# Hybrid windowed attention and gated recurrence block with squared-ReLU feed-forward layer

A Trainium2 kernel in Tile, and a series of changes to it. Each change is traced through the code, then its result is given.

The kernel normalises 16 meta rows and 1024 token rows, transposes them on TensorE into eight hi/lo pairs `u`, and forms most of its fp32 products from three matmuls on split operands. A loop over `b` fills `u` piece by piece and projects keys, values, the first queries and the first recurrence input; `scores` and `attend` then run per head pair while `next_fill` slips most of the remaining projections in at lower priority. Gates, decay and a `tensor_tensor_scan` make the recurrence, after which the output projection and the feed-forward products follow. Most SBUF tiles come from tags of the `slab` pool with fixed slot counts (`bufs`), and PSUM banks from four tags of two. Tile adds the waits for data and for slots; `behind` and `chained` add order edges on top of them.

## The inputs

The reference program's inputs, by name, type and shape:

~~~text
x: float32 [1, 1024, 1024]
meta_tokens: float32 [16, 1024]
g_pre_mix: float32 [1, 1024]
w_in: float32 [1, 1024, 1792]
conv_w: float32 [1, 4, 512]
conv_b: float32 [1, 512]
w_a: float32 [1, 8, 64, 64]
b_a: float32 [1, 512]
w_x: float32 [1, 8, 64, 64]
b_x: float32 [1, 512]
lru_lambda: float32 [1, 512]
attn_sinks: float32 [1, 8]
w_out: float32 [1, 1024, 1024]
g_post_mix: float32 [1, 1024]
g_pre_ffn: float32 [1, 1024]
w_ff1: float32 [1, 1024, 4096]
w_ff2: float32 [1, 4096, 1024]
g_post_ffn: float32 [1, 1024]
~~~

## The kernel

This version passes the check below. Parts that the changes do not touch are left out, as marked.

~~~python
import math
from contextlib import ExitStack, contextmanager
import concourse.bass as bass
import concourse.tile as tile
from concourse import mybir
from concourse.masks import make_identity
from concourse._compat import with_exitstack
F32 = mybir.dt.float32
F32R = mybir.dt.float32r
AF = mybir.ActivationFunctionType
ALU = mybir.AluOpType
PSUM = bass.MemoryType.PSUM
DRAM = bass.MemoryType.DRAM
P = 128
D = 1024
KC = D // P
T = 1024
NMETA = 16
TT = T + NMETA
HD = 64
NPAIR = 4
NLRU = 4
DFF = 4096
NFF = DFF // P
EPS = 1e-6
NEG = -1e30
FILL_LAG = 1000
Q_COL, K_COL, V_COL, X_COL, Y_COL = 0, 512, 640, 768, 1280
# ... lines 29 to 35 left out
):
# ... lines 37 to 39 left out
    const = ctx.enter_context(tc.tile_pool(name="const", bufs=1))
    small = ctx.enter_context(tc.tile_pool(name="small", bufs=4))
    slab = ctx.enter_context(tc.tile_pool(name="slab", bufs=1))
    ps = ctx.enter_context(tc.tile_pool(name="ps", bufs=2, space=PSUM))
    dpool = ctx.enter_context(tc.tile_pool(name="dpool", bufs=1, space=DRAM))
    bufs = {"raw": 2, "ws": 4, "a": 16, "b": 17, "c": 8, "d": 4, "e": 2}
    uid = [0]
    def slot(tag, shape, dt=F32):
        uid[0] += 1
        return slab.tile(shape, dt, tag=tag, name=f"{tag}{uid[0]}", bufs=bufs[tag])
    def pair(tag, shape):
        return slot(tag, shape, F32R), slot(tag, shape, F32R)
    def bank(tag, shape=(P, 512)):
        uid[0] += 1
        return ps.tile(list(shape), F32, tag=tag, name=f"ps_{tag}{uid[0]}")
    def f32(ap):
        return ap.bitcast(F32)
    @contextmanager
    def deferred(n):
        tc.cur_priority += n
        yield
        tc.cur_priority -= n
    last_lut = [None]
    def lut(*args, **kwargs):
        ins = nc.scalar.activation(*args, **kwargs).ins
        if last_lut[0] is not None:
            tc.add_manual_dep(
                ins, last_lut[0],
                mybir.DependencyInfo(
                    mybir.DependencyClass.NoSync, mybir.DependencyReason.DATA
                ),
                reason="lut",
            )
        last_lut[0] = ins.name
        return ins
    def split(hi, lo, src, eng=None):
        if eng is None:
            nc.scalar.copy(hi, src)
        else:
            eng.tensor_copy(hi, src)
        low = nc.vector.tensor_tensor(lo, src, f32(hi), op=ALU.subtract).ins
        mark[0] = low.name
        return low
    mark = [None]
    def behind(name, *inss):
        for ins in inss:
            tc.add_manual_dep(
                ins, name,
                mybir.DependencyInfo(
                    mybir.DependencyClass.NoSync, mybir.DependencyReason.DATA
                ),
                reason="order",
            )
    def split_scaled(hi, lo, src, scale):
        high = nc.scalar.activation(hi, src, AF.Copy, scale=scale).ins
        low = nc.vector.scalar_tensor_tensor(
            lo, src, scale, f32(hi), op0=ALU.mult, op1=ALU.subtract
        ).ins
        return high, low
    def mm3(dst, lhs, rhs, start, stop):
        (lh, ll), (rh, rl) = lhs, rhs
        nc.tensor.matmul(dst, lh, rh, start=start, stop=False, skip_group_check=True)
        nc.tensor.matmul(dst, lh, rl, start=False, stop=False, skip_group_check=True)
        last_mm[0] = nc.tensor.matmul(
            dst, ll, rh, start=False, stop=stop, skip_group_check=True
        ).ins.name
    last_mm = [None]
    ident = const.tile([P, P], F32, name="ident")
    make_identity(nc, ident)
    meta_t = slot("d", [NMETA, D])
    nc.sync.dma_start(meta_t, meta_tokens)
    xt = []
    def load_x(i):
        t_ = slot("c", [P, D])
        nc.sync.dma_start(t_, x[i * P : (i + 1) * P, :])
        xt.append(t_)
    load_x(0)
    load_x(1)
    g_r = const.tile([16, P], F32, name="g_r")
    nc.sync.dma_start(g_r[0:8, :], g_pre_mix.rearrange("o (k p) -> (o k) p", p=P))
    nc.sync.dma_start(g_r[8:16, :], g_pre_ffn.rearrange("o (k p) -> (o k) p", p=P))
    gcol = const.tile([P, 16], F32, name="gcol")
    pg = bank("o")
    nc.tensor.transpose(pg[:, :16], g_r, ident[:16, :16])
    nc.vector.tensor_copy(gcol, pg[:, :16])
    g_mix_col, g_ffn_col = gcol[:, 0:8], gcol[:, 8:16]
    half_pow = const.tile([P, 1], F32, name="half_pow")
    nc.gpsimd.memset(half_pow, -0.5)
    def rstd_of(ssq_parts, n=P):
        ms = small.tile([P, 1], F32, name="ms", tag="ms")
        if len(ssq_parts) == 1:
            nc.gpsimd.tensor_scalar(ms[:n], ssq_parts[0], EPS, None, op0=ALU.add)
        else:
            nc.vector.scalar_tensor_tensor(
                ms[:n], ssq_parts[0], EPS, ssq_parts[1], op0=ALU.add, op1=ALU.add
            )
        rs = small.tile([P, 1], F32, name="rs", tag="rs")
        last_pow[0] = nc.gpsimd.tensor_tensor(
            rs[:n], ms[:n], half_pow[:n], op=ALU.pow
        ).ins.name
        return rs[:n]
    last_pow = [None]
    eps_col = const.tile([P, 1], F32, name="eps_col")
    def load_root(ins):
        nc.gpsimd.memset(eps_col, EPS)
        root = small.tile([P, 1], F32, name="root", tag="root")
        behind(ins.name, lut(root, eps_col, AF.Sqrt))
    def root_rstd(ssq, bias, n=P):
        sd = small.tile([P, 1], F32, name="sd", tag="sd")
        lut(sd[:n], ssq, AF.Sqrt, bias=bias)
        rs = small.tile([P, 1], F32, name="rs", tag="rs")
        nc.vector.reciprocal(rs[:n], sd[:n])
        return rs[:n]
    def load_cols(cols, tag="ws"):
        raw = slot("raw", [P, KC, P])
        o = 0
        for c0, n in cols:
            w, lo = c0
            nc.sync.dma_start(
                raw[:, :, o : o + n],
                w[:, lo : lo + n].rearrange("(k p) c -> p k c", p=P),
            )
            o += n
        hi, lo_ = pair(tag, [P, KC, P])
        split(hi, lo_, raw)
        return hi, lo_
    def w_q(j):
        return load_cols(
            [((w_in, Q_COL + HD * j), HD), ((w_in, Q_COL + HD * (j + 4)), HD)]
        )
    def w_x_chunk(c):
        return load_cols([((w_in, X_COL + P * c), P)])
    def w_y_chunk(c):
        return load_cols([((w_in, Y_COL + P * c), P)])
    u = [pair("a", [P, TT]) for _ in range(KC)]
    RMS_SC = 1.0 / math.sqrt(D)
    def norm_rows(src, n, link=False):
        xn = slot("d", [P, D])
        ssq = small.tile([P, 1], F32, name="ssq", tag="ssq")
        ins = nc.scalar.activation(
            xn[:n], src, AF.Square, scale=RMS_SC, accum_out=ssq[:n]
        ).ins
        if link:
            chained(0, ins)
        rs = rstd_of([ssq[:n]], n)
        ins = nc.vector.tensor_scalar(xn[:n], src, rs, None, op0=ALU.mult).ins
        if link:
            chained(1, ins)
        return xn
    def project(w, pieces, sink):
        wh, wl = w
        for t0, n in pieces:
            acc = bank("acc")
            for kc in range(KC):
                uh, ul = u[kc]
                mm3(
                    acc[:, :n], (wh[:, kc, :], wl[:, kc, :]),
                    (uh[:, t0 : t0 + n], ul[:, t0 : t0 + n]),
                    kc == 0, kc == KC - 1,
                )
            sink(acc[:, :n], t0, n)
    def part(acc, w, piece, k, last=2):
        t0, n = piece
        for kc in range(KC):
            last_mm[0] = nc.tensor.matmul(
                acc[:, :n], w[k // 2][:, kc, :], u[kc][k % 2][:, t0 : t0 + n],
                start=k == 0 and kc == 0, stop=k == last and kc == KC - 1,
                skip_group_check=True,
            ).ins.name
    ALL = [(0, 272), (272, 256), (528, 256), (784, 256)]
    REAL2 = [(16, 512), (528, 512)]
    khh = [slot("b", [P, T], F32R) for _ in range(2)]
    kl = [slot("b", [P, T], F32R) for _ in range(2)]
    HALF = (slice(0, HD), slice(HD, P))
    for h in range(2):
        nc.gpsimd.memset(f32(kl[h][HALF[1 - h]]), 0.0)
    zeros = slot("ws", [P, 512], F32R)
    nc.vector.memset(f32(zeros), 0.0)
    vm = const.tile([P, 2, P], F32R, name="vm")
    flip = [0]
    idle = bank("acc")
    def load(n, cols, after=None):
        for _ in range(n):
            ins = nc.tensor.matmul(
                idle[:, :cols], zeros[:, :P], zeros[:, :cols], start=True, stop=True,
                skip_group_check=True,
            ).ins
            if after:
                behind(after, ins)
        return ins.name
    load(7, 512)
    load(6, 256)
    def normed(b):
        rows = [(meta_t, NMETA)] if b == 0 else []
        rows += [(xt[2 * b], P), (xt[2 * b + 1], P)]
        return [(norm_rows(s[:m], m), m) for s, m in rows]
    last = [None, None]
    def chained(e, ins):
        if last[e] is not None:
            behind(last[e], ins)
        last[e] = ins.name
    def high_w(raw, tag="ws"):
        hi, lo = pair(tag, [P, KC, P])
        chained(0, nc.scalar.copy(hi, raw).ins)
        return hi, lo
    def low_w(w, raw):
        chained(1, nc.vector.tensor_tensor(w[1], raw, f32(w[0]), op=ALU.subtract).ins)
    def transposed(b, xn, after=None):
        t0, n = ALL[b]
        for kc in range(KC):
            flip[0] += 1
            pt = bank(("pt", "o", "s")[flip[0] % 3])
            o = 0
            for s, m in xn:
                ins = nc.tensor.transpose(
                    pt[:, o : o + m], s[:m, kc * P : (kc + 1) * P], ident[:m, :m]
                )
                if after:
                    behind(after, ins.ins)
                o += m
            uh, ul = u[kc]
            high = split_scaled(
                uh[:, t0 : t0 + n], ul[:, t0 : t0 + n], pt[:, :n],
                g_mix_col[:, kc : kc + 1],
            )
            if b == 0:
                chained(0, high[0])
                chained(1, high[1])
    def fetch(cols, tag="raw"):
        raw = slot(tag, [P, KC, P])
        o = 0
        for lo, n in cols:
            nc.sync.dma_start(
                raw[:, :, o : o + n],
                w_in[:, lo : lo + n].rearrange("(k p) c -> p k c", p=P),
            )
            o += n
        return raw
    def split_w(raw, tag="ws"):
        hi, lo_ = pair(tag, [P, KC, P])
        split(hi, lo_, raw)
        return hi, lo_
    xn = normed(0)
    rk = fetch([(K_COL, P)])
    rv = fetch([(V_COL, P)])
    rq = fetch([(Q_COL, HD), (Q_COL + 4 * HD, HD)], "e")
    load_x(2)
    load_x(3)
    rx = fetch([(X_COL, P)], "e")
    for i in range(4, 8):
        load_x(i)
    wk = high_w(rk, "b")
    transposed(0, xn)
    low_w(wk, rk)
    wv = high_w(rv, "b")
    low_w(wv, rv)
    wq = high_w(rq)
    low_w(wq, rq)
    km = slot("e", [P, 4, 2 * P], F32R)
    nc.gpsimd.memset(f32(km[:, 0:2, 0 : P - NMETA]), 0.0)
    nc.gpsimd.memset(f32(km[:, 2:4, :]), 0.0)
    nsink = const.tile([P, 8], F32, name="nsink")
    nc.sync.dma_start(nsink, attn_sinks[0].partition_broadcast(P))
    prm_r = slot("d", [8, 512])
    nc.sync.dma_start(prm_r[0:4, :], conv_w[0])
    for i, src in ((4, conv_b), (7, lru_lambda)):
        nc.sync.dma_start(prm_r[i : i + 1, :], src)
    for i, src in enumerate((b_a, b_x)):
        for s in range(2):
            nc.sync.dma_start(
                prm_r[5 + s : 6 + s, :].rearrange("o (c t k) -> t o c k", t=2, k=HD)[i ^ s],
                src.rearrange("o (c t k) -> t o c k", t=2, k=HD)[s],
            )
    vk = [slot("b", [P, 8, P], F32R) for _ in range(2)]
    vt = slot("c", [P, TT])
    def high_k(hh, src):
        return [nc.scalar.copy(hh[h][HALF[h]], src[HALF[h]]).ins for h in range(2)]
    def low_k(hh, lo, src):
        return [
            nc.vector.tensor_tensor(
                lo[h][HALF[h]], src[HALF[h]], f32(hh[h][HALF[h]]), op=ALU.subtract
            ).ins
            for h in range(2)
        ]
    def sink_k(acc, t0, n):
        o = NMETA if t0 == 0 else 0
        c = slice(t0 + o - NMETA, t0 - NMETA + n)
        parts = [([khh[0][:, c], khh[1][:, c]], [kl[0][:, c], kl[1][:, c]], acc[:, o:])]
        if o:
            m, mk = slice(0, NMETA + P), slice(P - NMETA, 2 * P)
            parts.append(
                ([km[:, 0, mk], km[:, 1, mk]], [km[:, 2, mk], km[:, 3, mk]], acc[:, m])
            )
        ops = [[], []]
        for hh, lo, src in parts:
            ops[0] += high_k(hh, src)
        for hh, lo, src in parts:
            ops[1] += low_k(hh, lo, src)
        if o:
            for e in range(2):
                for ins in ops[e]:
                    chained(e, ins)
    def sink_v(acc, t0, n):
        ins = nc.scalar.copy(vt[:, t0 : t0 + n], acc).ins
        if t0 == 0:
            chained(0, ins)
    def new_q():
        q = pair("b", [P, T])
        def sink_q(acc, t0, n):
            c = slice(t0 - NMETA, t0 - NMETA + n)
            for h in range(2):
                r = HALF[h]
                nc.scalar.activation(q[h][r, c], acc[r], AF.Copy, scale=-(HD ** -0.5))
            for h in range(2):
                r, o = HALF[h], HALF[1 - h]
                nc.vector.scalar_tensor_tensor(
                    q[h][o, c], acc[r], -(HD ** -0.5), f32(q[h][r, c]),
                    op0=ALU.mult, op1=ALU.subtract,
                )
        return q, sink_q
    def new_x(tag="d"):
        xr = slot(tag, [P, TT])
        def sink_x(acc, t0, n):
            nc.scalar.copy(xr[:, t0 : t0 + n], acc)
        return xr, sink_x
    done = [None, None]
    q0, sink_q0 = new_q()
    xr0, sink_x0 = new_x("c")
    for b in range(4):
        if b:
            transposed(b, xn if b == 1 else normed(b), done[b])
        piece = ALL[b]
        if b == 0:
            acc = [bank("acc"), bank("acc")]
            for a, w in zip(acc, (wk, wv)):
                part(a, w, piece, 0)
                part(a, w, piece, 1)
            xn = [(norm_rows(xt[2], P, True), P)]
            xn.append((norm_rows(xt[3], P, True), P))
            part(acc[0], wk, piece, 2)
            sink_k(acc[0][:, : piece[1]], *piece)
            part(acc[1], wv, piece, 2)
            sink_v(acc[1][:, : piece[1]], *piece)
            wx = high_w(rx)
            low_w(wx, rx)
            for w, (t0, n), sink, tag in (
                (wq, (16, 256), sink_q0, "o"), (wx, piece, sink_x0, "acc"),
            ):
                acc = bank(tag)
                for k in range(3):
                    part(acc, w, (t0, n), k)
                sink(acc[:, :n], t0, n)
            done.append(last_mm[0])
            continue
        if b == 2:
            continue
        if b == 3:
            piece = REAL2[1]
        for w, sink in ((wk, sink_k), (wv, sink_v), (wq, sink_q0), (wx, sink_x0)):
            project(w, [piece], sink)
            if w is wv:
                done.append(last_mm[0])
    for h in range(2):
        r, o, m = HALF[h], HALF[1 - h], slice(P - NMETA, 2 * P)
        nc.gpsimd.dma_start(f32(khh[h][o]), f32(khh[h][r]))
        nc.gpsimd.dma_start(f32(km[o, h, m]), f32(km[r, h, m]))
    prm = const.tile([P, NLRU, 8], F32, name="prm")
    pp = bank("o")
    for c in range(NLRU):
        nc.tensor.transpose(
            pp[:, c * 8 : (c + 1) * 8], prm_r[:, c * P : (c + 1) * P], ident[:8, :8]
        )
    nc.vector.tensor_copy(prm.rearrange("p a b -> p (a b)"), pp[:, :32])
    nc.vector.tensor_scalar(nsink, nsink, -1.0, None, op0=ALU.mult)
    above = const.tile([P, P], F32, name="above")
    nc.gpsimd.memset(above, 1.0)
    nc.gpsimd.affine_select(
        out=above, in_=above, pattern=[[1, P]], compare_op=ALU.is_gt, fill=0.0, base=0,
        channel_multiplier=-1,
    )
    above_i = above.bitcast(mybir.dt.int32)
    far = const.tile([P, P - NMETA], F32, name="far")
    nc.gpsimd.memset(far, -NEG)
    lam = prm[:, :, 7]
    sm = [const.tile([P, NLRU], F32, name=f"sm{i}") for i in range(5)]
    base_e = const.tile([P, NLRU], F32, name="base_e")
# ... lines 426 to 440 left out
    m8sp = const.tile([P, NLRU], F32, name="m8sp")
    m4sp = const.tile([P, NLRU], F32, name="m4sp")
    nc.vector.tensor_scalar(m8sp, sv, -8.0, None, op0=ALU.mult)
    nc.vector.tensor_scalar(m4sp, sv, -4.0, None, op0=ALU.mult)
    def put_v(dst, src):
        for h in range(2):
            hi, lo = dst[h][..., HALF[h]], dst[h][..., HALF[1 - h]]
            split(hi, lo, src[..., HALF[h]])
    vmt = const.tile([P, P], F32, name="vmt")
# ... lines 450 to 461 left out
    def at_pair(cp):
        for half in range(2):
            at[half][cp] = pair("b", [P, 2, 512])
    def scores(j, half, q):
        sn = slot("c", [P, 2, 4, P + 1])
        negm = small.tile([P, 2, 4], F32, name="negm", tag="negm")
        den = small.tile([P, 2, 4], F32, name="den", tag="den")
        rden = small.tile([P, 2, 4], F32, name="rden", tag="rden")
        for h in range(2):
            nc.gpsimd.tensor_copy(
                sn[:, h, :, P], nsink[:, j + 4 * h : j + 4 * h + 1].to_broadcast([P, 4])
            )
        for h in range(2):
            for bp in range(2):
                sp_ = bank("s", (P, 2, 256))
                def qk(dst, b, hi, lo):
                    c = slice(b * P, (b + 1) * P)
                    nc.tensor.matmul(
                        dst, q[h][:, c], hi, start=True, stop=False,
                        skip_group_check=True,
                    )
                    nc.tensor.matmul(
                        dst, q[h][:, c], lo, start=False, stop=True,
                        skip_group_check=True,
                    )
                for i in range(2):
                    b = 4 * half + 2 * bp + i
                    if b == 0:
                        qk(sp_[:, i, :], b, km[:, h, :], km[:, 2 + h, :])
                    else:
                        c = slice((b - 1) * P, (b + 1) * P)
                        qk(sp_[:, i, :], b, khh[h][:, c], kl[h][:, c])
                s_ = sn[:, h, 2 * bp : 2 * bp + 2, 0:P]
                nc.scalar.copy(s_, sp_[:, :, P:256])
                nc.vector.copy_predicated(
                    s_, above_i.rearrange("p (a b) -> p a b", a=1).to_broadcast([P, 2, P]),
                    sp_[:, :, 0:P],
                )
                if half == 0 and bp == 0:
                    w = slice(0, P - NMETA)
                    nc.vector.copy_predicated(sn[:, h, 0, w], above_i[:, w], far)
            nc.vector.tensor_reduce(
                negm[:, h, :], sn[:, h], axis=mybir.AxisListType.X, op=ALU.min
            )
            for k in range(4):
                lut(
                    sn[:, h, k, :], sn[:, h, k, :], AF.Exp, scale=-1.0,
                    bias=negm[:, h, k : k + 1], accum_out=den[:, h, k : k + 1],
                )
            nc.vector.reciprocal(rden[:, h, :], den[:, h, :])
# ... lines 512 to 516 left out
    def attend(j, half, sn):
# ... lines 518 to 533 left out
        for h in range(2):
            po = bank("o")
            def av(kb, oc, n, pc, first, last):
                v = vm[:, h, :] if kb == 0 else vk[h][:, kb - 1, :]
                for k, p_ in enumerate(pp[h]):
                    nc.tensor.matmul(
                        po[:, oc : oc + n], v, p_[:, pc : pc + n],
                        start=first and k == 0, stop=last and k == 1,
                        skip_group_check=True,
                    )
# ... lines 544 to 553 left out
        split(ah[:, j % 2, :], al[:, j % 2, :], flat[:, 0:512])
    xc = [None] * NLRU
    def conv(c, xr, tag="d"):
        y = slot(tag, [P, TT])
        nc.vector.tensor_scalar(
            y, xr, prm[:, c, 3:4], prm[:, c, 4:5], op0=ALU.mult, op1=ALU.add
        )
        for k in (2, 1, 0):
            s = 3 - k
            nc.vector.scalar_tensor_tensor(
                y[:, s:], xr[:, : TT - s], prm[:, c, k : k + 1], y[:, s:],
                op0=ALU.mult, op1=ALU.add,
            )
        xc[c] = y
    ys, y_copies = [None] * NLRU, {}
    def fill_q(j):
        def run(w):
            q, sink = new_q()
            project(w, REAL2, sink)
            qs[j] = q
        return run
    def fill_x(c):
        def run(w):
            xr, sink = new_x()
            project(w, ALL, sink)
            conv(c, xr, "b" if c == 3 else "d")
        return run
    def fill_y(c):
        def run(w):
            y = slot("b" if c in (1, 2) else "d", [P, T])
            def sink(acc, t0, n):
                ins = nc.vector.tensor_copy(y[:, t0 - NMETA : t0 - NMETA + n], acc).ins
                y_copies.setdefault(c, ins.name)
            project(w, REAL2, sink)
            ys[c] = y
        return run
# ... lines 590 to 592 left out
    for kind, j in (("q", 1), ("x", 1), ("q", 2), ("x", 2), ("q", 3), ("x", 3)):
        if kind == "q":
            fills.append((lambda j=j: w_q(j), fill_q(j)))
        else:
            fills.append((lambda j=j: w_x_chunk(j), fill_x(j)))
    for c in range(NLRU):
        fills.append((lambda c=c: w_y_chunk(c), fill_y(c)))
    loaded = [fills[0][0]()]
    def next_fill():
        i = len(loaded) - 1
        if i + 1 < len(fills):
            loaded.append(fills[i + 1][0]())
        else:
            loaded.append(None)
        fills[i][1](loaded[i])
    prev = None
    for j in range(NPAIR):
        for half in range(2):
            if j % 2 == 0 and half == 0:
                at_pair(j // 2)
            gate_after = last_lut[0]
            sn = scores(j, half, qs[j])
            if True:
                with deferred(FILL_LAG):
                    next_fill()
            if prev is not None:
                attend(*prev)
            prev = (j, half, sn)
    attend(*prev)
    graw = slot("e", [P, NLRU, P])
    for i, w in enumerate((w_a, w_x)):
        for s in range(2):
            nc.sync.dma_start(
                graw[HALF[s], :, HALF[i ^ s]],
                w[0, s::2].rearrange("n c d -> c n d"),
            )
    gw = slot("e", [P, 2, NLRU, P], F32R)
    behind(gate_after, nc.scalar.copy(gw[:, 0], graw).ins)
    nc.vector.tensor_tensor(gw[:, 1], graw, f32(gw[:, 0]), op=ALU.subtract)
    rg = [None] * NLRU
    def gates(c):
        ch, cl = pair("b", [P, TT])
        split(ch, cl, xc[c])
        z = [slot("c", [P, TT]) for _ in range(2)]
        for t0, n in ((0, 348), (348, 348), (696, 344)):
            acc = []
            for s in range(2):
                flip[0] += 1
                acc.append(bank(("s", "pt", "o")[flip[0] % 3]))
            for k, (a, b) in enumerate(((0, ch), (0, cl), (1, ch))):
                for s in range(2):
                    nc.tensor.matmul(
                        acc[s][:, :n], gw[HALF[s], a, c, :], b[HALF[s], t0 : t0 + n],
                        start=k == 0, stop=k == 2, skip_group_check=True,
                    )
            for s in range(2):
                lut(
                    z[s][:, t0 : t0 + n], acc[s][:, :n], AF.Sigmoid,
                    bias=prm[:, c, 5 + s : 6 + s],
                )
        rg[c] = z
    def gather(c):
        z, gi = rg[c], slot("b" if c > 1 else "c", [P, TT])
        first = nc.vector.tensor_copy(gi[HALF[0]], z[0][HALF[1]]).ins
        nc.gpsimd.tensor_copy(z[0][HALF[1]], z[1][HALF[1]])
        nc.vector.tensor_copy(gi[HALF[1]], z[1][HALF[0]])
        nc.vector.tensor_tensor(gi, gi, xc[c], op=ALU.mult)
        rg[c] = z[0], gi
        return first
    av = [None] * NLRU
    def decay(c):
        r = rg[c][0]
        av[c] = slot("b", [P, TT])
        lut(av[c], r, AF.Exp, scale=m8sp[:, c : c + 1])
        lut(r, r, AF.Tanh, scale=m4sp[:, c : c + 1])
    def recur(c):
        r, gi = rg[c]
        lut(r, r, AF.Sqrt, scale=-1.0)
        nc.vector.scalar_tensor_tensor(r, av[c], 1.0, r, op0=ALU.add, op1=ALU.mult)
        nc.vector.tensor_tensor(gi, gi, r, op=ALU.mult)
        nc.vector.tensor_tensor_scan(r, av[c], gi, 0.0, op0=ALU.mult, op1=ALU.add)
    def rec_out(c, half, eng=None):
        o = 512 * half
        y, h = ys[c][:, o : o + 512], rg[c][0]
        nc.vector.tensor_tensor(y, y, h[:, NMETA + o : NMETA + o + 512], op=ALU.mult)
        ah, al = at[half][2 + c // 2]
        split(ah[:, c % 2, :], al[:, c % 2, :], y, eng)
    wo_raw = [None] * KC
    def load_wo(kc, tag):
        raw = slot(tag, [P, D])
        if kc < 4:
            nc.sync.dma_start(raw[0:HD, :], w_out[HD * kc : HD * kc + HD, :])
            o = HD * (kc + 4)
            nc.sync.dma_start(raw[HD:P, :], w_out[o : o + HD, :])
        else:
            nc.sync.dma_start(raw, w_out[P * kc : P * kc + P, :])
        wo_raw[kc] = raw
    wo = [None] * KC
    def split_wo(kc, tag, eng=None):
        wo[kc] = pair(tag, [P, D])
        split(wo[kc][0], wo[kc][1], wo_raw[kc], eng)
    for c in range(NLRU):
        gates(c)
        if c < 2:
            gather(c)
    next_fill()
    for c in (2, 3):
        behind(y_copies[2], gather(c))
    next_fill()
    for cs in ((0, 1), (2, 3)):
        for c in cs:
            decay(c)
        for c in cs:
            recur(c)
        if cs[0] == 0:
# ... lines 708 to 710 left out
            load_wo(3, "raw")
            split_wo(0, "ws", nc.vector)
            for kc in range(1, 4):
                split_wo(kc, "a")
# ... lines 715 to 719 left out
        for c in cs:
            rec_out(c, 0, nc.vector if c == 1 else None)
        for kc in range(4 + cs[0], 6 + cs[0]):
            load_wo(kc, ("d", "raw")[kc % 2])
# ... lines 724 to 730 left out
    t4_dram = dpool.tile([P, 2, 4, 512], F32, name="t4_dram")
    u2f = [[None] * 4 for _ in range(2)]
    def out_mm(t, po, kcs):
        half, o = t // 4, (t % 4) * P
        s = slice(o, o + P)
        for n in range(2):
            c = slice(512 * n, 512 * n + 512)
            for kc in kcs:
                ah, al = at[half][kc // 2]
                mm3(
                    po[n], (ah[:, kc % 2, s], al[:, kc % 2, s]),
                    (wo[kc][0][:, c], wo[kc][1][:, c]), kc == 0, kc == KC - 1,
                )
    def out_banks(t):
        tag = ("pt", "o", "acc", "s", "pt", "acc", "s", "pt")[t]
        return [bank(tag), bank(tag)]
    def out_norm(t, po):
# ... lines 748 to 750 left out
        ssq = [small.tile([P, 1], F32, name=f"sq{n}", tag=f"sq{n}") for n in range(2)]
# ... lines 752 to 764 left out
        ssq2 = small.tile([P, 1], F32, name="ssq", tag="ssq")
# ... lines 766 to 768 left out
        return xr
    def u2_tiles(t, xn):
        half = t // 4
        if u2f[half][0] is None:
# ... lines 773 to 794 left out
    def w1_load(dst, b, p, a0, a1):
        c0 = 256 * p
        nc.sync.dma_start(dst, w1v[b][:, :, c0 + P * a0 : c0 + P * a1])
    def combine(dst, x0, x1, op):
        return nc.vector.tensor_tensor(dst, x0, x1, op=op).ins
    def operand(tiles):
        pairs = []
        for t_ in tiles:
            hi, lo = pair("b", [P, 2, 512])
            split(hi, lo, t_)
            pairs.append((hi, lo))
        return pairs
    def product(acc, w, op, first):
        wh, wl = w
        for kc in range(4):
            hh, ll = op[kc // 2]
            mm3(
                acc, (wh[:, kc, :], wl[:, kc, :]), (hh[:, kc % 2, :], ll[:, kc % 2, :]),
                first and kc == 0, kc == 3,
            )
    LO, HI = slice(0, P), slice(P, 2 * P)
    s_dram = dpool.tile([16, P, 4, 256], F32, name="s_dram")
# ... lines 817 to 840 left out
    def early(b, p0, hl):
        raw = slot("raw", [P, 2, 4, P])
        for k in range(2):
            w1_load(raw[:, k], b, p0 + k, 0, 1)
        split(*hl, raw)
        return {p0 + k: (hl[0][:, k], hl[1][:, k]) for k in range(2)}
    a11_early, a12_early = {}, {}
    def fetch_b(p):
        r1 = slot(("e", "raw")[p % 2], [P, 4, 256])
        nc.sync.dma_start(r1, s_dram[p])
        return r1
    def prep_b(p):
        hi, lo = pair("ws", [P, 4, 256])
        split(hi, lo, raw_b.pop(p))
        return (hi[:, :, HI], lo[:, :, HI]), (hi[:, :, LO], lo[:, :, LO])
    def fetch_c(p):
        r1 = slot(("e", "raw")[third.index(p) % 2], [P, 4, 256])
        w1_load(r1, 1, p, 0, 2)
        return r1
    def prep_c(p):
        r1 = raw_c.pop(p)
        hi, lo = pair("ws", [P, 4, 256])
        split(hi, lo, r1)
        return (hi[:, :, LO], lo[:, :, LO]), (hi[:, :, HI], lo[:, :, HI])
    fb = {k: [None] * 8 for k in ("11", "12", "21", "22")}
    FTAG = {
# ... lines 867 to 869 left out
    def block(k, p):
        q = p // 2
        if fb[k][q] is None:
            fb[k][q] = slot(FTAG[k][q], [P, 2, 512])
        return fb[k][q][:, p % 2, :]
    def activate(k, q):
        t_ = fb[k][q]
        nc.scalar.activation(t_, t_, AF.Relu)
        return nc.scalar.activation(t_, t_, AF.Square).ins
# ... lines 879 to 885 left out
    ESH = [P, 2, 4, P]
    def p1(p, w):
        ya[p] = bank(("acc", "s")[p // 2 % 2])
        product(ya[p], w, b11, True)
        nc.scalar.copy(block("11", p), ya[p])
    def p2(p, w):
        y2 = bank("pt")
        product(y2, w, b21, True)
        nc.vector.tensor_tensor(block("11", p), y2, block("11", p), op=ALU.add)
# ... lines 895 to 918 left out
    def t_sums(c):
        for i in range(2):
            combine(t3[i][:, :, c], u2f[1][2 + i][:, :, c], u2f[1][i][:, :, c], ALU.subtract)
            combine(t2[i][:, :, c], t3[i][:, :, c], u2f[0][i][:, :, c], ALU.add)
            hi, lo = ot2[i]
            split(hi[:, :, c], lo[:, :, c], t2[i][:, :, c])
# ... lines 925 to 938 left out
    def t_rest(k):
        i = k % 2
        if k < 2:
            behind(mark[0], combine(u2f[1][i], u2f[1][i], u2f[0][i], ALU.subtract))
        elif k < 4:
            behind(mark[0], combine(t2[i], u2f[0][2 + i], t2[i], ALU.subtract))
        else:
            hl = pair("a", [P, 2, 512])
            late = mark[0]
            behind(late, split(*hl, t2[i]))
            for n in range(2):
                nc.sync.dma_start(t4_dram[:, n, 2 * i : 2 * i + 2, :], f32(hl[n]))
# ... lines 951 to 970 left out
    def p5(p):
        yb[p] = bank(("pt", "o")[p % 2])
        product(yb[p], wb[p][0], ot1, True)
        nc.vector.tensor_tensor(block("22", p), yb[p], block("21", p), op=ALU.add)
# ... lines 975 to 996 left out
    def product_by_parts(acc, w, op):
        for k, (a, b) in enumerate(((0, 0), (1, 0), (0, 1))):
            for kc in range(4):
                nc.tensor.matmul(
                    acc, w[a][:, kc, :], op[kc // 2][b][:, kc % 2, :],
                    start=k == 0 and kc == 0, stop=k == 2 and kc == 3,
                    skip_group_check=True,
                )
    w2v = w_ff2.rearrange("(q s a p) (b c) -> q a b p s c", s=2, a=2, p=P, b=2)
    ADD, SUB = ALU.add, ALU.subtract
    PLAN = [
# ... lines 1008 to 1015 left out
    LASTW = [
# ... lines 1017 to 1019 left out
    def fetch_2(n):
# ... lines 1021 to 1033 left out
        return raws
    def prep_2(n, tag="ws"):
        i, q = steps[n]
        fx, wx, _ = PLAN[i]
# ... lines 1038 to 1081 left out
    COLS = (slice(0, 512), slice(512, 1024))
    def squares(sq, src, n):
        p_ = small.tile([P, 1], F32, name=f"sq{n}", tag=f"sq{n}")
        nc.scalar.activation(sq, src, AF.Square, scale=RMS_SC, accum_out=p_)
        return p_
    def finish_early(j):
        acc = facc["1", j]
        o = slot("a", [P, D])
        ssq = [squares(o[:, c], acc[:, c], n) for n, c in enumerate(COLS)]
        nc.scalar.activation(ssq[0], ssq[0], AF.Identity, bias=eps_col)
        rs = root_rstd(ssq[1], ssq[0])
        nc.vector.scalar_tensor_tensor(
            o, acc, rs, gffn_b, op0=ALU.mult, op1=ALU.mult
        )
        t = 4 + j
        nc.gpsimd.dma_start(out[t * P : (t + 1) * P, :], o, accum_op=ALU.add)
    halves = {}
    def finish_half(j):
        o = slot("a", [P, D])
        acc, c = facc["0", j], COLS[1]
        ssq = small.tile([P, 1], F32, name=f"late{j}", tag=f"late{j}", bufs=1)
        nc.scalar.activation(
            o[:, c], acc[:, c], AF.Square, scale=RMS_SC, accum_out=ssq
        )
        nc.scalar.activation(ssq, ssq, AF.Identity, bias=eps_col)
        h = None
        if j > 2:
            h = slot("d", [P, D])
            nc.sync.dma_start(h, out[j * P : (j + 1) * P, :])
            behind(w_low[0], combine(o[:, c], acc[:, c], gffn_b[:, c], ALU.mult))
        halves[j] = h, o, ssq
    def finish_late(j, y, parts):
        h, o, ssq = halves[j]
        acc = facc["0", j]
        for k, c in enumerate(parts):
            yield k
            ins = combine(acc[:, c], y[k], acc[:, c], ALU.add)
            if k == 1:
                behind(w_low[0], ins)
            if j < 3:
                w_low[0] = nc.vector.scalar_tensor_tensor(
                    o, acc, root_rstd(squares(o[:, c], acc[:, c], 0), ssq), gffn_b,
                    op0=ALU.mult, op1=ALU.mult,
                ).ins.name
                nc.gpsimd.dma_start(out[j * P : (j + 1) * P, :], o, accum_op=ALU.add)
                continue
            part = small.tile([P, 1], F32, name=f"part{k}", tag=f"part{k}")
            nc.vector.tensor_tensor_reduce(
                out=o[:, c], in0=acc[:, c], in1=acc[:, c], scale=RMS_SC * RMS_SC,
                scalar=ssq, op0=ALU.mult, op1=ALU.add, accum_out=part,
            )
            ssq = part
            if k == 1:
                rs = root_rstd(ssq, 0.0)
            w_low[0] = combine(o[:, c], acc[:, c], gffn_b[:, c], ALU.mult).name
        if j < 3:
            return
        for c, eng in zip(COLS[::-1], (nc.sync, nc.scalar)):
            w_low[0] = nc.vector.scalar_tensor_tensor(
                o[:, c], o[:, c], rs, h[:, c], op0=ALU.mult, op1=ALU.add
            ).ins.name
            eng.dma_start(out[j * P : (j + 1) * P, c], o[:, c])
    written = set()
    def evict(i, j, y, late):
        for half, b, sign in PLAN[i][2]:
            if (half, j) not in facc:
                facc[half, j] = slot("b" if half == "1" else "a", [P, D])
            dst = facc[half, j][:, COLS[b]]
            if (half, j, b) not in written:
                written.add((half, j, b))
                nc.scalar.activation(dst, y, AF.Copy, scale=sign)
            elif sign > 0:
                behind(late, combine(dst, y, dst, ALU.add))
            else:
                behind(late, combine(dst, dst, y, ALU.subtract))
    def step_mm(acc, j, q, ops, cols):
        fh, fl, wh, wl = ops
        c = slice(j * P, (j + 1) * P)
        for s_ in range(2):
            mm3(
                acc, (fh[:, s_, c], fl[:, s_, c]),
                (wh[:, s_, cols], wl[:, s_, cols]),
                q == 0 and s_ == 0, q == 7 and s_ == 1,
            )
    HALVES = (slice(0, 256), slice(256, 512))
    def col_parts(i, j):
        return HALVES if i == 6 and j == 3 else COLS[:1]
    LAST = 3
    EARLY = [(5, 3), (5, 5), (5, 7), (6, 1)]
# ... lines 1171 to 1204 left out
_INS = ['x', 'meta_tokens', 'g_pre_mix', 'w_in', 'conv_w', 'conv_b', 'w_a', 'b_a', 'w_x',
        'b_x', 'lru_lambda', 'attn_sinks', 'w_out', 'g_post_mix', 'g_pre_ffn', 'w_ff1',
        'w_ff2', 'g_post_ffn']
_OUTS = [((1, 1024, 1024), 'float32')]
def kernel(**inputs):
# ... lines 1210 to 1218 left out
    for name in _INS:
        a = _np.ascontiguousarray(inputs[name])
        arrays[f"in_{name}_dram"] = a
        args.append(nc.dram_tensor(f"in_{name}_dram", a.shape, _mybir.dt.from_np(a.dtype), kind="ExternalInput").ap())
    for i, (shape, dtype) in enumerate(_OUTS):
        dt = _mybir.dt.from_np(_np.dtype(dtype))
        args.append(nc.dram_tensor(f"out_{i}_dram", shape, dt, kind="ExternalOutput").ap())
# ... lines 1226 to 1231 left out
~~~

## The check

Each version is built for the chip and then run in the instruction-level simulator with its race detector on. The run must end, and the outputs must be finite and agree with the reference within bounds. A version can fail by a data race (a PSUM bank conflict among them), a semaphore race, a deadlock, NaN or inf, wrong values, a read of memory that it has not written, or a refusal by the build. The simulator fills memory that was never written with NaN and refuses most reads of bytes that still belong to an earlier tile. Tile gives a tile its slot at its first write; tiles of one tag take their slots in the order in which the code first writes them, while other ready work may be reordered; a deadlock over slots is found when the kernel is built.

## Change 1, to the kernel above

~~~diff
--- before.py
+++ after.py
@@ -375,17 +375,15 @@
                 part(a, w, piece, 0)
                 part(a, w, piece, 1)
             xn = [(norm_rows(xt[2], P, True), P)]
-            xn.append((norm_rows(xt[3], P, True), P))
             part(acc[0], wk, piece, 2)
             sink_k(acc[0][:, : piece[1]], *piece)
+            xn.append((norm_rows(xt[3], P, True), P))
             part(acc[1], wv, piece, 2)
             sink_v(acc[1][:, : piece[1]], *piece)
             wx = high_w(rx)
             low_w(wx, rx)
-            for w, (t0, n), sink, tag in (
-                (wq, (16, 256), sink_q0, "o"), (wx, piece, sink_x0, "acc"),
-            ):
-                acc = bank(tag)
+            for w, (t0, n), sink in ((wq, (16, 256), sink_q0), (wx, piece, sink_x0)):
+                acc = bank("acc")
                 for k in range(3):
                     part(acc, w, (t0, n), k)
                 sink(acc[:, :n], t0, n)
~~~

The change moves the `norm_rows` call for `xt[3]` after `sink_k`, and puts the first `wq` accumulator in a bank of tag `acc` instead of `o`. Two things are to be checked: whether the `chained` order that now runs from `sink_k` into `norm_rows` is free of a cycle, and whether the two `acc` banks are released by `sink_k` and `sink_v` before the `wq` and `wx` accumulators need them.

With `link` set, `norm_rows` passes its Square to `chained(0, ins)` and its `tensor_scalar` to `chained(1, ins)`. Chain 0 now runs: Square of `xt[2]`, four `high_k` copies, Square of `xt[3]`, the `sink_v` copy, the `high_w(rx)` copy. Each link names an instruction already traced, so these edges point backwards in the code, as the data edges do. The `xt[3]` tile also needs one of four `d` slots. `prm_r` holds one and the `xt[2]` tile another; the three `normed(0)` tiles are last read by `transposed(0)`, whose results the `wk` matmuls need anyway. No cycle forms.

Tag `acc` has two banks; once the `idle` matmuls are done, `acc[0]` and `acc[1]` hold both. The last readers are the four copies and four subtracts of `sink_k` for `acc[0]`, and one `nc.scalar.copy` in `sink_v` for `acc[1]`. The `wq` and `wx` accumulators come next. The `sink_v` copy stands behind the `xt[3]` Square, which needs a loaded row tile and a `d` slot and neither new accumulator. Both banks therefore come free.

Verdict: it passes the check.

Result: the version passed the check.

## Change 2, to the kernel above

~~~diff
--- before.py
+++ after.py
@@ -206,7 +206,8 @@
                 start=k == 0 and kc == 0, stop=k == last and kc == KC - 1,
                 skip_group_check=True,
             ).ins.name
-    ALL = [(0, 272), (272, 256), (528, 256), (784, 256)]
+    ALL = [(0, 272), (272, 256), (528, 512)]
+    THIRDS = [(0, 348), (348, 348), (696, 344)]
     REAL2 = [(16, 512), (528, 512)]
     khh = [slot("b", [P, T], F32R) for _ in range(2)]
     kl = [slot("b", [P, T], F32R) for _ in range(2)]
@@ -231,7 +232,7 @@
     load(6, 256)
     def normed(b):
         rows = [(meta_t, NMETA)] if b == 0 else []
-        rows += [(xt[2 * b], P), (xt[2 * b + 1], P)]
+        rows += [(t_, P) for t_ in xt[2 * b : 2 * b + (4 if b == 2 else 2)]]
         return [(norm_rows(s[:m], m), m) for s, m in rows]
     last = [None, None]
     def chained(e, ins):
@@ -365,7 +366,7 @@
     done = [None, None]
     q0, sink_q0 = new_q()
     xr0, sink_x0 = new_x("c")
-    for b in range(4):
+    for b in range(3):
         if b:
             transposed(b, xn if b == 1 else normed(b), done[b])
         piece = ALL[b]
@@ -391,14 +392,11 @@
                 sink(acc[:, :n], t0, n)
             done.append(last_mm[0])
             continue
-        if b == 2:
-            continue
-        if b == 3:
-            piece = REAL2[1]
-        for w, sink in ((wk, sink_k), (wv, sink_v), (wq, sink_q0), (wx, sink_x0)):
-            project(w, [piece], sink)
-            if w is wv:
-                done.append(last_mm[0])
+        project(wk, [piece], sink_k)
+        project(wv, [piece], sink_v)
+        project(wq, [piece], sink_q0)
+        project(wx, [piece], sink_x0)
+        done.append(last_mm[0])
     for h in range(2):
         r, o, m = HALF[h], HALF[1 - h], slice(P - NMETA, 2 * P)
         nc.gpsimd.dma_start(f32(khh[h][o]), f32(khh[h][r]))
@@ -575,7 +573,7 @@
     def fill_x(c):
         def run(w):
             xr, sink = new_x()
-            project(w, ALL, sink)
+            project(w, THIRDS, sink)
             conv(c, xr, "b" if c == 3 else "d")
         return run
     def fill_y(c):
@@ -634,7 +632,7 @@
         ch, cl = pair("b", [P, TT])
         split(ch, cl, xc[c])
         z = [slot("c", [P, TT]) for _ in range(2)]
-        for t0, n in ((0, 348), (348, 348), (696, 344)):
+        for t0, n in THIRDS:
             acc = []
             for s in range(2):
                 flip[0] += 1
~~~

The change merges the last two pieces of `ALL` into one of 512 columns, shortens the loop to three passes, and gives `fill_x` and `gates` the pieces in `THIRDS`. Two things are to be checked: whether the pieces of `ALL` and `THIRDS` each cover all 1040 columns once, and whether the four `d` slots can hold the `norm_rows` tiles that `transposed(2)` needs while `prm_r` is live.

The pieces of `ALL` start at 0, 272 and 528 with widths 272, 256 and 512, so they end at 1040 without overlap, and 512 fp32 columns fill one bank exactly. `THIRDS` ends at 348, 696 and 1040. Coverage holds.

Tag `d` has four slots. `prm_r` takes one before the loop and is read only by the transposes into `pp` after it. `normed(2)` now makes four `norm_rows` tiles, for `xt[4]` to `xt[7]`. Three take the remaining slots. None of them can leave, since `transposed` reads every tile again for each `kc` up to 7, and `kc` 6 needs a bank of tag `s`, of which `kc` 0 and 3 hold both until `split_scaled` has read them, and so until the transposes of the `xt[7]` tile. The Square of `xt[7]` therefore waits for `prm_r`.

`prm_r` leaves once `pp` is transposed, and `pp` needs a bank of tag `o`. In `transposed(2)` `flip` runs from 17 to 24, so `kc` 2 and 5 use both `o` banks, and their first writes precede `pp` in the code. Each is read by `split_scaled` over all 512 columns and so waits for the transpose of the `xt[7]` tile. That tile waits for `prm_r`, and the circle is closed.

Verdict: it deadlocks.

Result: the version deadlocked.

~~~text
DeadlockException: Deadlock detected!
Tile raw127_992 (needed by I-993, InstDMACopy from kernel.py::158) is waiting for a slot of tag 'raw' of pool 'slab' (bufs=2); all of that tag's slots are held by raw103_817, raw115_878.
Tile d85_561 (needed by I-563, InstActivation from kernel.py::179) is waiting for a slot of tag 'd' of pool 'slab' (bufs=4); all of that tag's slots are held by d55_239, d82_537, d83_545, d84_553.
Tile ws104_820 (needed by I-822, InstTensorCopy from kernel.py::77) is waiting for a slot of tag 'ws' of pool 'slab' (bufs=4); all of that tag's slots are held by ws52_230, ws53_231, ws66_328, ws67_329.
Tile ps_s92_611 (needed by I-612, InstMatmult from kernel.py::255) is waiting for a slot of tag 's' of pool 'ps' (bufs=2); all of that tag's slots are held by ps_s86_569, ps_s89_590.
[cut]
~~~

## Change 3, to the kernel above

~~~diff
--- before.py
+++ after.py
@@ -365,7 +365,7 @@
     done = [None, None]
     q0, sink_q0 = new_q()
     xr0, sink_x0 = new_x("c")
-    for b in range(4):
+    for b in range(3):
         if b:
             transposed(b, xn if b == 1 else normed(b), done[b])
         piece = ALL[b]
~~~

The change runs the loop over `b` for three passes instead of four and leaves its body as it was. Two things are to be checked: whether columns 784 to 1039 of every pair in `u` are written before `fill_q`, `fill_x` and `fill_y` project from them, and whether the second halves of `khh`, `kl`, `vt`, `q0` and `xr0` are written before they are read.

Columns 784 to 1039 of `u` are written by `split_scaled` inside `transposed(3)`, with the piece `(784, 256)`. The passes are now 0, 1 and 2, and `transposed(2)` ends at column 783. The fills project with `REAL2` or `ALL`, which both run to 1040, so they would read unwritten columns. Those matmuls are traced later, most of them under `deferred(FILL_LAG)`.

An earlier reader stands directly after the loop. `sink_k` writes `khh[0]` rows 0 to 63: pass 0 gives columns 0 to 255 and pass 1 gives 256 to 511. Pass 2 leaves through `continue`, and the `REAL2[1]` projection, which belongs to `b == 3`, is never traced. `nc.gpsimd.dma_start(f32(khh[h][o]), f32(khh[h][r]))` for `h` 0 then reads rows 0 to 63 over all 1024 columns, so columns 512 to 1023 have had no writer. Its source waits only for the first two passes' copies, which puts it ahead of the deferred fills.

The same half of `kl`, `vt`, `q0` and `xr0` is missing too. On a chip, stale bytes would become keys for blocks 4 to 7.

Verdict: it reads memory that it has not written, or goes out of bounds.

Result: the version read memory that it had not written, or went out of bounds.

~~~text
RuntimeError: Attempt to read data for sbuf tensor b21_106 (id: 30) accessed memory that's partially uninitialized
~~~

## Change 4, to the kernel above

~~~diff
--- before.py
+++ after.py
@@ -326,7 +326,7 @@
         c = slice(t0 + o - NMETA, t0 - NMETA + n)
         parts = [([khh[0][:, c], khh[1][:, c]], [kl[0][:, c], kl[1][:, c]], acc[:, o:])]
         if o:
-            m, mk = slice(0, NMETA + P), slice(P - NMETA, 2 * P)
+            m, mk = slice(0, NMETA), slice(P - NMETA, P)
             parts.append(
                 ([km[:, 0, mk], km[:, 1, mk]], [km[:, 2, mk], km[:, 3, mk]], acc[:, m])
             )
~~~

The change narrows the second part in `sink_k`, so that it copies only the `NMETA` meta columns into `km`. Two things are to be checked: whether columns `P` to `2 * P` of `km[:, h, :]` hold the first block's keys when `qk` reads them for `b == 0`, and whether the later `nc.gpsimd.dma_start` on `km[r, h, m]` reads only written columns.

`km` has shape `[P, 4, 2 * P]`. One memset clears columns 0 to 111 of planes 0 and 1; the other clears planes 2 and 3 whole. In planes 0 and 1 the columns from 112 up come from the later DMA in one half of the rows and only from `sink_k` in the other. With `mk` equal to `slice(P - NMETA, P)` it now writes columns 112 to 127, and columns 128 to 255 of those rows have no writer. `qk` for `b == 0` still takes all 256 columns of `km[:, h, :]`, so the half meant to hold the first block's keys does not.

The DMA after the loop meets this first, because `qk` also reads what that DMA writes. Its `m` is still `slice(P - NMETA, 2 * P)`, so `km[r, h, m]` covers 144 columns, of which 16 are written and 128 are not.

Tag `e` has two slots, first given to `rq` and `rx`. `rx` stays live until pass 0 splits it, so `km` sits in the slot of `rq`. Both tiles are 4096 bytes per partition, and the 128 columns still hold bytes of `rq`. On a chip, query weights would serve as keys.

Verdict: it reads memory that it has not written, or goes out of bounds.

Result: the version read memory that it had not written, or went out of bounds.

~~~text
RuntimeError: Attempt to read data for sbuf tensor e54_234 (id: 64) accessed memory that's potentially conflicting with
  - e32_157 (line 49, id: 50)
~~~

## Change 5, on top of change 1

~~~diff
--- before.py
+++ after.py
@@ -389,14 +389,11 @@
                 sink(acc[:, :n], t0, n)
             done.append(last_mm[0])
             continue
-        if b == 2:
-            continue
-        if b == 3:
-            piece = REAL2[1]
-        for w, sink in ((wk, sink_k), (wv, sink_v), (wq, sink_q0), (wx, sink_x0)):
-            project(w, [piece], sink)
-            if w is wv:
-                done.append(last_mm[0])
+        project(wk, [piece], sink_k)
+        project(wv, [piece], sink_v)
+        project(wq, [piece], sink_q0)
+        project(wx, [piece], sink_x0)
+        done.append(last_mm[0])
     for h in range(2):
         r, o, m = HALF[h], HALF[1 - h], slice(P - NMETA, 2 * P)
         nc.gpsimd.dma_start(f32(khh[h][o]), f32(khh[h][r]))
~~~

The change makes passes 1 to 3 of the loop each project their own piece of `ALL` through four direct `project` calls, and appends to `done` after `wx`. Two things are to be checked: whether these pieces write every column of `khh`, `vt`, `q0` and `xr0` that is read later, and whether `done[b]` names an already traced matmul whenever `transposed` takes it.

Pass 0 projects `(0, 272)` for `wk`, `wv` and `wx` and `(16, 256)` for `wq`; passes 1 to 3 use `(272, 256)`, `(528, 256)` and `(784, 256)` for all four. `sink_k` and `sink_q` shift by `NMETA`, so `khh` and `q0` receive 0–255, 256–511, 512–767 and 768–1023, which is all of `T`. `sink_v` and `sink_x` do not shift, and `vt` and `xr0` receive 272 columns and then three times 256, which is all 1040. Each pass projects only columns of `u` that its own `transposed(b)` call has written.

`done` starts as `[None, None]`. Pass 0 appends entry 2 after its `wx` matmuls, pass 1 entry 3, pass 2 entry 4 and pass 3 entry 5. `transposed` runs at the head of a pass: pass 1 takes `done[1]`, which is `None`; pass 2 takes entry 2, traced in pass 0; pass 3 takes entry 3, traced in pass 1. Each index exists and, apart from the `None`, names an earlier matmul, so the added edges point backwards and by themselves close no circle.

Verdict: it passes the check.

Result: the version passed the check.

## Change 6, to the kernel above

~~~diff
--- before.py
+++ after.py
@@ -115,7 +115,7 @@
         xt.append(t_)
     load_x(0)
     load_x(1)
-    g_r = const.tile([16, P], F32, name="g_r")
+    g_r = slot("e", [16, P])
     nc.sync.dma_start(g_r[0:8, :], g_pre_mix.rearrange("o (k p) -> (o k) p", p=P))
     nc.sync.dma_start(g_r[8:16, :], g_pre_ffn.rearrange("o (k p) -> (o k) p", p=P))
     gcol = const.tile([P, 16], F32, name="gcol")
~~~

The change takes `g_r` from the two-slot tag `e` of `slab` instead of the `const` pool. Two things are to be checked: whether the transpose into `pg` has read `g_r` before a later `e` tile takes its slot, and whether `rq`, `rx`, `km`, `graw` and `gw` can still each get an `e` slot in code order without a cycle of waits.

`g_r` is filled by two DMAs, rows 0 to 7 and 8 to 15, and read once, by `nc.tensor.transpose(pg[:, :16], g_r, ident[:16, :16])`. Tile releases a slot only after every accessor of its tile, so the next owner's first write waits for that transpose. The transpose needs the two DMAs, `ident` and the first bank of tag `o`, all traced earlier.

The two `e` slots go to `g_r` and `rq`. `rx` is third: its DMA on `nc.sync` waits for the transpose, and the sync DMAs queued after it are not among the transpose's inputs. `km` is fourth and waits for `rq`, last read by `low_w(wq, rq)`. That subtract follows `transposed(0)`, which needs `gcol` but neither `rx` nor `km`. `graw` follows `rx`, last read by `low_w(wx, rx)` in pass 0. `gw` follows `km`, whose last reads are the `qk` matmuls of `scores`, traced before `graw`. Every wait for a slot points to a reader that stands earlier in the code, so no cycle exists, and `rx` overwrites the old bytes in full.

Verdict: it passes the check.

Result: the version passed the check.

## Change 7, on top of change 5

~~~diff
--- before.py
+++ after.py
@@ -115,7 +115,7 @@
         xt.append(t_)
     load_x(0)
     load_x(1)
-    g_r = const.tile([16, P], F32, name="g_r")
+    g_r = slot("e", [16, P])
     nc.sync.dma_start(g_r[0:8, :], g_pre_mix.rearrange("o (k p) -> (o k) p", p=P))
     nc.sync.dma_start(g_r[8:16, :], g_pre_ffn.rearrange("o (k p) -> (o k) p", p=P))
     gcol = const.tile([P, 16], F32, name="gcol")
@@ -213,22 +213,12 @@
     HALF = (slice(0, HD), slice(HD, P))
     for h in range(2):
         nc.gpsimd.memset(f32(kl[h][HALF[1 - h]]), 0.0)
-    zeros = slot("ws", [P, 512], F32R)
-    nc.vector.memset(f32(zeros), 0.0)
+    zero = slot("ws", [P, 512])
+    nc.vector.memset(zero, 0.0)
+    km = const.tile([P, 4, P], F32R, name="km")
     vm = const.tile([P, 2, P], F32R, name="vm")
+    nc.vector.tensor_copy(km.rearrange("p a b -> p (a b)"), zero)
     flip = [0]
-    idle = bank("acc")
-    def load(n, cols, after=None):
-        for _ in range(n):
-            ins = nc.tensor.matmul(
-                idle[:, :cols], zeros[:, :P], zeros[:, :cols], start=True, stop=True,
-                skip_group_check=True,
-            ).ins
-            if after:
-                behind(after, ins)
-        return ins.name
-    load(7, 512)
-    load(6, 256)
     def normed(b):
         rows = [(meta_t, NMETA)] if b == 0 else []
         rows += [(xt[2 * b], P), (xt[2 * b + 1], P)]
@@ -295,9 +285,6 @@
     low_w(wv, rv)
     wq = high_w(rq)
     low_w(wq, rq)
-    km = slot("e", [P, 4, 2 * P], F32R)
-    nc.gpsimd.memset(f32(km[:, 0:2, 0 : P - NMETA]), 0.0)
-    nc.gpsimd.memset(f32(km[:, 2:4, :]), 0.0)
     nsink = const.tile([P, 8], F32, name="nsink")
     nc.sync.dma_start(nsink, attn_sinks[0].partition_broadcast(P))
     prm_r = slot("d", [8, 512])
@@ -307,7 +294,7 @@
     for i, src in enumerate((b_a, b_x)):
         for s in range(2):
             nc.sync.dma_start(
-                prm_r[5 + s : 6 + s, :].rearrange("o (c t k) -> t o c k", t=2, k=HD)[i ^ s],
+                prm_r[5 + s : 6 + s, :].rearrange("o (c t k) -> t o c k", t=2, k=HD)[i],
                 src.rearrange("o (c t k) -> t o c k", t=2, k=HD)[s],
             )
     vk = [slot("b", [P, 8, P], F32R) for _ in range(2)]
@@ -326,7 +313,7 @@
         c = slice(t0 + o - NMETA, t0 - NMETA + n)
         parts = [([khh[0][:, c], khh[1][:, c]], [kl[0][:, c], kl[1][:, c]], acc[:, o:])]
         if o:
-            m, mk = slice(0, NMETA + P), slice(P - NMETA, 2 * P)
+            m, mk = slice(0, NMETA), slice(P - NMETA, P)
             parts.append(
                 ([km[:, 0, mk], km[:, 1, mk]], [km[:, 2, mk], km[:, 3, mk]], acc[:, m])
             )
@@ -395,7 +382,7 @@
         project(wx, [piece], sink_x0)
         done.append(last_mm[0])
     for h in range(2):
-        r, o, m = HALF[h], HALF[1 - h], slice(P - NMETA, 2 * P)
+        r, o, m = HALF[h], HALF[1 - h], slice(P - NMETA, P)
         nc.gpsimd.dma_start(f32(khh[h][o]), f32(khh[h][r]))
         nc.gpsimd.dma_start(f32(km[o, h, m]), f32(km[r, h, m]))
     prm = const.tile([P, NLRU, 8], F32, name="prm")
@@ -482,7 +469,8 @@
                 for i in range(2):
                     b = 4 * half + 2 * bp + i
                     if b == 0:
-                        qk(sp_[:, i, :], b, km[:, h, :], km[:, 2 + h, :])
+                        qk(sp_[:, i, 0:P], b, km[:, h, :], km[:, 2 + h, :])
+                        qk(sp_[:, i, P:256], b, khh[h][:, 0:P], kl[h][:, 0:P])
                     else:
                         c = slice((b - 1) * P, (b + 1) * P)
                         qk(sp_[:, i, :], b, khh[h][:, c], kl[h][:, c])
@@ -575,7 +563,7 @@
         return run
     def fill_y(c):
         def run(w):
-            y = slot("b" if c in (1, 2) else "d", [P, T])
+            y = slot("b" if c == 1 else "d", [P, T])
             def sink(acc, t0, n):
                 ins = nc.vector.tensor_copy(y[:, t0 - NMETA : t0 - NMETA + n], acc).ins
                 y_copies.setdefault(c, ins.name)
@@ -618,7 +606,7 @@
     for i, w in enumerate((w_a, w_x)):
         for s in range(2):
             nc.sync.dma_start(
-                graw[HALF[s], :, HALF[i ^ s]],
+                graw[HALF[s], :, HD * i : HD * i + HD],
                 w[0, s::2].rearrange("n c d -> c n d"),
             )
     gw = slot("e", [P, 2, NLRU, P], F32R)
@@ -645,15 +633,13 @@
                     z[s][:, t0 : t0 + n], acc[s][:, :n], AF.Sigmoid,
                     bias=prm[:, c, 5 + s : 6 + s],
                 )
-        rg[c] = z
-    def gather(c):
-        z, gi = rg[c], slot("b" if c > 1 else "c", [P, TT])
-        first = nc.vector.tensor_copy(gi[HALF[0]], z[0][HALF[1]]).ins
-        nc.gpsimd.tensor_copy(z[0][HALF[1]], z[1][HALF[1]])
-        nc.vector.tensor_copy(gi[HALF[1]], z[1][HALF[0]])
-        nc.vector.tensor_tensor(gi, gi, xc[c], op=ALU.mult)
-        rg[c] = z[0], gi
-        return first
+        gi = f32(ch)
+        for s in range(2):
+            nc.gpsimd.dma_start(gi[HALF[s]], z[s][HALF[1]])
+        nc.gpsimd.dma_start(z[0][HALF[1]], z[1][HALF[0]])
+        rg[c] = *z, gi
+    def scaled_x(c):
+        return nc.vector.tensor_tensor(rg[c][1], rg[c][2], xc[c], op=ALU.mult).ins
     av = [None] * NLRU
     def decay(c):
         r = rg[c][0]
@@ -661,7 +647,7 @@
         lut(av[c], r, AF.Exp, scale=m8sp[:, c : c + 1])
         lut(r, r, AF.Tanh, scale=m4sp[:, c : c + 1])
     def recur(c):
-        r, gi = rg[c]
+        r, gi, _ = rg[c]
         lut(r, r, AF.Sqrt, scale=-1.0)
         nc.vector.scalar_tensor_tensor(r, av[c], 1.0, r, op0=ALU.add, op1=ALU.mult)
         nc.vector.tensor_tensor(gi, gi, r, op=ALU.mult)
@@ -688,12 +674,10 @@
         split(wo[kc][0], wo[kc][1], wo_raw[kc], eng)
     for c in range(NLRU):
         gates(c)
-        if c < 2:
-            gather(c)
-    next_fill()
-    for c in (2, 3):
-        behind(y_copies[2], gather(c))
-    next_fill()
+    for c in range(2, NLRU):
+        next_fill()
+        for k in (0, 1) if c == 2 else (2, 3):
+            behind(y_copies[c], scaled_x(k))
     for cs in ((0, 1), (2, 3)):
         for c in cs:
             decay(c)
~~~

The change shrinks `km`, drops the `idle` matmuls, replaces `gather` by DMAs and `scaled_x`, and gives the `fill_y` tile for `c == 2` tag `d`. Two things are to be checked: whether that tile can get a `d` slot before the `scaled_x` calls placed behind `y_copies[2]`, and whether the DMAs put each gate half on the partitions of its channels in `z[0]` and `gi`.

Tag `d` has four slots. `conv` defaults to tag `d`, and `fill_x` gives it `b` for `c` 3 alone, so `xc[0]`, `xc[1]` and `xc[2]` hold three, and the `fill_y` tile for `c` 0 holds the fourth. The tile for `c` 2 now asks for a fifth.

Every release runs through `scaled_x`. `xc[0]` and `xc[1]` are last read by `scaled_x(0)` and `scaled_x(1)`, both placed behind `y_copies[2]`, the first copy into the waiting tile. `xc[2]` is last read by `scaled_x(2)`, behind `y_copies[3]`; that tile is also `d` and is first written after the one for `c` 2. The tile for `c` 0 is read in `rec_out(0, 0)`, which needs `recur(0)` and so the product of `scaled_x(0)`. The copy waits for a slot, and all four slots wait for the copy.

The DMAs do hold: `z[s]` has gate x on partitions 64–127, moved to `gi[HALF[s]]`, and gate a of the second half goes from `z[1][HALF[0]]` to `z[0][HALF[1]]`. The circle over `d` alone stops the build.

Verdict: it deadlocks.

Result: the version deadlocked.

~~~text
DeadlockException: Deadlock detected!
Tile d334_2627 (needed by I-2653, InstTensorCopy from kernel.py::568) is waiting for a slot of tag 'd' of pool 'slab' (bufs=4); all of that tag's slots are held by d113_931, d146_1227, d188_1620, d251_2135.
Tile ps_acc338_2683 (needed by I-2684, InstMatmult from kernel.py::101) is waiting for a slot of tag 'acc' of pool 'ps' (bufs=2); all of that tag's slots are held by ps_acc335_2628, ps_acc336_2654.
Tile a348_2767 (needed by I-2769, InstTensorCopy from kernel.py::77) is waiting for a slot of tag 'a' of pool 'slab' (bufs=16); all of that tag's slots are held by a10_94, a11_95, a12_96, a13_97, a14_98, a15_99, a16_100, a17_101, a18_102, a19_103, a20_104, a21_105, a6_90, a7_91, a8_92, a9_93.
[cut]
~~~
